# A change to a kernel

A Trainium2 kernel in Tile for eight cores. Each change is traced through the code before it is run; then its result is given, and at the end why.

## The inputs

From the reference program:

~~~python
D_MODEL = 1024
BATCH = 1
SEQ = 1024
DEPTH = 2
CTX_LEN = 256
GRID_W = 64
N_MIXERS = 3
MIXER_POOL = 0
MIXER_ATTN = 1
MIXER_RET = 2
POOL_WINDOWS = (2, 4, 8, 16)
POOL_GROUP = D_MODEL // 4
ATTN_HEADS = 8
ATTN_KV_HEADS = 2
ATTN_HEAD_DIM = D_MODEL // ATTN_HEADS
ATTN_GROUP = ATTN_HEADS // ATTN_KV_HEADS
Q_BLOCK = 128
ROPE_THETA = 10000.0
RET_HEADS = 4
RET_DK = D_MODEL // RET_HEADS
RET_DV = 2 * D_MODEL // RET_HEADS
RET_CHUNK = 128
D_FF = 2816
CONV_WIDTH = 3
EPS = 1e-6
kernel_name = 'hybrid_pool_gqa_retention_convffn_dit'
_drawn_inputs = setup_float32
def setup_float32(seed: int = 0) -> dict:
    key = jax.random.key(0)
    ks = jax.random.split(key, 22)
    n_pool, n_attn, n_ret = _layer_counts()
    d = D_MODEL
    def nrm(k, shape):
        return jax.random.normal(k, shape, jnp.float32)
    def w(k, shape, fan_in, gain=1.0):
        return nrm(k, shape) * (gain * fan_in ** -0.5)
    def ones_noise(k, shape):
        return 1.0 + 0.05 * nrm(k, shape)
    decay_base = jnp.asarray(np.log(2.0 ** (5 + np.arange(RET_HEADS)) - 1.0).astype(np.float32))
    return {
        'x': nrm(ks[0], (BATCH, SEQ, d)),
        'c': nrm(ks[1], (BATCH, d)),
        'ctx': nrm(ks[2], (BATCH, CTX_LEN, d)),
        'c_ctx': nrm(ks[3], (d,)),
        'ada_w': w(ks[4], (DEPTH, d, 6 * d), d, 0.5),
        'ada_b': 0.01 * nrm(ks[5], (DEPTH, 6 * d)),
        'norm_w': ones_noise(ks[6], (DEPTH, 2, d)),
        'pool_w': w(ks[7], (n_pool, 4, POOL_GROUP, POOL_GROUP), POOL_GROUP),
        'pool_b': 0.01 * nrm(ks[8], (n_pool, d)),
        'pool_scale': ones_noise(ks[9], (n_pool, d)),
        'attn_w_qkv': w(ks[10], (n_attn, d, (ATTN_HEADS + 2 * ATTN_KV_HEADS) * ATTN_HEAD_DIM), d),
        'attn_q_gain': ones_noise(ks[11], (n_attn, ATTN_HEAD_DIM)),
        'attn_k_gain': ones_noise(ks[12], (n_attn, ATTN_HEAD_DIM)),
        'attn_w_o': w(ks[13], (n_attn, ATTN_HEADS * ATTN_HEAD_DIM, d), ATTN_HEADS * ATTN_HEAD_DIM),
        'ret_w_in': w(ks[14], (n_ret, d, 2 * RET_HEADS * RET_DK + 2 * RET_HEADS * RET_DV), d),
        'ret_decay_logit': decay_base[None, None, :] + 0.1 * nrm(ks[15], (n_ret, 2, RET_HEADS)),
        'ret_gn_w': ones_noise(ks[16], (n_ret, RET_HEADS * RET_DV)),
        'ret_w_out': w(ks[17], (n_ret, RET_HEADS * RET_DV, d), RET_HEADS * RET_DV),
        'ffn_w_up': w(ks[18], (DEPTH, d, 2 * D_FF), d),
        'ffn_conv_w': w(ks[19], (DEPTH, CONV_WIDTH, 2 * D_FF), CONV_WIDTH),
        'ffn_conv_b': 0.01 * nrm(ks[20], (DEPTH, 2 * D_FF)),
        'ffn_w_down': w(ks[21], (DEPTH, D_FF, d), D_FF),
    }
def setup_float32(seed=0):
    import zlib
    import numpy as np
    out = dict(_drawn_inputs(seed))
    spreads = {}
    factors = {'ctx': 8.0,
     'c_ctx': 3.441,
     'ada_b': 3.839,
     'pool_b': 8.0,
     'pool_scale': 3.914,
     'attn_q_gain': 8.0,
     'attn_k_gain': 8.0,
     'ffn_conv_b': 8.0}
    for name, (base, spread) in spreads.items():
        noise = np.random.default_rng([zlib.crc32(name.encode()), seed]).standard_normal(out[name].shape)
        drawn = base * np.exp(spread * noise) if base else spread * noise
        out[name] = __import__('jax').numpy.asarray(drawn.astype(out[name].dtype))
    for name, factor in factors.items():
        out[name] = (out[name] * factor).astype(out[name].dtype)
    return out
def setup_inputs():
    return {k: jnp.asarray(v).astype(jnp.bfloat16) for k, v in setup_float32(0).items()}
~~~

## The kernel

This version passes the check below. Parts that the changes do not touch are left out, as marked.

~~~python
import numpy as np
import ml_dtypes
import concourse.bass as bass
from concourse import mybir
P = 128
D = 1024
KT = 8
R = 8
G8 = [list(range(8))]
FF = 2816
FS = FF // 8
MT = [(0, 128), (128, 128), (256, 96)]
EPS = 1e-6
WINS = (2, 4, 8, 16)
ACT = mybir.ActivationFunctionType
ALU = mybir.AluOpType
AX = mybir.AxisListType
BF = mybir.dt.bfloat16
F32 = mybir.dt.float32
def input_shard_spec():
    return {}
def _pool_tables():
    def block(s, starts, rows, t0s, n):
        out = np.zeros((R, P, 5, n), np.float32)
        for r in range(R):
            for i in range(n):
                t = t0s[r] + i
                for w, win in enumerate(WINS):
                    lo, hi = max(t - win // 2, 0), min(t + win // 2, s)
                    for u in range(lo, hi):
                        assert 0 <= u - starts[r] < rows
                        out[r, u - starts[r], w, i] += 1.0 / (hi - lo)
                    out[r, t - starts[r], w, i] -= 1.0
                out[r, t - starts[r], 4, i] = 1.0
        return out.reshape(R, P, 5 * n)
    a = block(1024, [56 * r for r in range(R)], 128, [64 * r for r in range(R)], 64)
    b = block(1024, [504 + 56 * r for r in range(R)], 128, [512 + 64 * r for r in range(R)], 64)
    c = block(256, [24 * r for r in range(R)], 88, [32 * r for r in range(R)], 32)
    t = np.concatenate([a, b, c], axis=2)
    return t.reshape(R * P, -1).astype(ml_dtypes.bfloat16)
def _rope_tables():
    inv = 10000.0 ** (-np.arange(0, 64, 2, dtype=np.float32) / 64.0)
    out = np.zeros((R, P, 2, 2, 2, 32), np.float32)
    for r in range(R):
        for p in range(P):
            t = (p // 64) * 512 + 64 * r + p % 64
            for axis, pos in enumerate((t // 64, t % 64)):
                ang = np.float32(pos) * inv
                out[r, p, 0, axis, :, :] = np.cos(ang)[None]
                out[r, p, 1, axis, 0, :] = -np.sin(ang)
                out[r, p, 1, axis, 1, :] = np.sin(ang)
    return out.reshape(R * P, 256)
def kernel(tc, ins, outs):
# ... lines 54 to 59 left out
    pid_act = nc.scalar.partition_id()
    from contextlib import ExitStack, contextmanager
    nb = [0]
    with ExitStack() as es:
        cst = es.enter_context(tc.sbuf_pool(name="cst", bufs=1))
        wp = es.enter_context(tc.sbuf_pool(name="wp", bufs=1))
        wk = es.enter_context(tc.sbuf_pool(name="wk", bufs=1))
        ps = es.enter_context(tc.psum_pool(name="ps", bufs=1))
        pre_es = es.enter_context(ExitStack())
# ... lines 69 to 71 left out
        def strict(*engines):
            traced = nc.cur_bb.bb.instructions
            start = len(traced)
            yield
            traced = nc.cur_bb.bb.instructions
            prev = {}
            for k, i in enumerate(traced):
                if i.engine in engines:
                    if k >= start and i.engine in prev:
                        tc.add_manual_dep(i, prev[i.engine].name, mybir.DependencyInfo(mybir.DependencyClass.NoSync, mybir.DependencyReason.DATA), reason="program order")
                    prev[i.engine] = i
        PE_, DV_, AC_ = mybir.EngineType.PE, mybir.EngineType.DVE, mybir.EngineType.Activation
        ring = {"banks": list(range(8)), "i": 0}
        def set_ring(banks):
            ring["banks"], ring["i"] = banks, 0
        def bank(shape, dt=F32, at=None):
            if at is None:
                at = ring["banks"][ring["i"] % len(ring["banks"])]
                ring["i"] += 1
            nb[0] += 1
            return ps.tile(shape, dt, name=f"bk{nb[0]}", offset=2048 * at)
        sp, ac = nc.sync, nc.scalar
        def after(later, earlier):
            tc.add_manual_dep(later.ins, earlier.ins.name, mybir.DependencyInfo(mybir.DependencyClass.Sync, mybir.DependencyReason.DATA), reason="load order")
        rows_c = pre.tile([16, P], BF, name="rows_c")
        sp.dma_start(out=rows_c[0:8, :], in_=ins["c"][0].rearrange("(k p) -> k p", p=P))
        ac.dma_start(out=rows_c[8:16, :], in_=ins["c_ctx"].rearrange("(k p) -> k p", p=P))
        ident = cst.tile([P, P], BF, name="ident")
        ac.dma_start(out=ident[:], in_=id_d[:, :])
        wa0 = pre.tile([P, KT, 640], BF, name="wa0")
        for c0, cn in ((0, 384), (384, 256)):
            sp.dma_start(
                out=wa0[:, :, c0 : c0 + cn],
                in_=ins["ada_w"][0][:, bass.ds(pid_sp * 640 + 1024 + c0, cn)].rearrange("(k p) n -> p k n", p=P),
            )
        xsc = pre.tile([P, D], BF, name="xsc")
        ac.dma_start(out=xsc[0:88, :], in_=ctx[0, bass.ds(pid_act * 24, 88), :])
        ptab = pre.tile([P, 800], BF, name="ptab")
        ac.dma_start(out=ptab[:], in_=pt_d[bass.ds(pid_act * P, P), :])
        xs0 = pre.tile([P, D], BF, name="xs0")
        ac.dma_start(out=xs0[:], in_=x[0, bass.ds(pid_act * 56, 128), :])
        rows1 = pre.tile([P, P], BF, name="rows1")
        sp.dma_start(out=rows1[0:96, :], in_=ins["ada_b"].rearrange("l (t p) -> (l t) p", p=P))
        sp.dma_start(out=rows1[96:128, :], in_=ins["norm_w"].rearrange("l j (t p) -> (l j t) p", p=P))
        rows2 = pre.tile([16, P], BF, name="rows2")
        sp.dma_start(out=rows2[0:8, :], in_=ins["pool_b"].rearrange("l (t p) -> (l t) p", p=P))
        sp.dma_start(out=rows2[8:16, :], in_=ins["pool_scale"].rearrange("l (t p) -> (l t) p", p=P))
        xs1 = pre.tile([P, D], BF, name="xs1")
        ac.dma_start(out=xs1[:], in_=x[0, bass.ds(pid_act * 56 + 504, 128), :])
        pw = pre.tile([P, 4, 2, 256], BF, name="pw")
        sp.dma_start(out=pw[:], in_=ins["pool_w"][0].rearrange("g (k p) n -> p g k n", p=P))
        rowsv = pre.tile([16, FS], BF, name="rowsv")
        for av in range(2):
            sp.dma_start(out=rowsv[8 * av : 8 * av + 6, :], in_=ins["ffn_conv_w"].rearrange("l q f -> (l q) f")[:, bass.ds(pid_sp * FS + av * FF, FS)])
            sp.dma_start(out=rowsv[8 * av + 6 : 8 * av + 8, :], in_=ins["ffn_conv_b"][:, bass.ds(pid_sp * FS + av * FF, FS)])
        wup = [wp.tile([P, KT, 2, FS], BF, name="wup0"), None]
        wdn = [wp.tile([P, 3, D], BF, name=f"wdn{l}") for l in range(2)]
        wqkv = wp.tile([P, KT, 1536], BF, tag="wq", name="wqkv")
        wo = wp.tile([P, KT, D], BF, tag="wo", name="wo")
        wa1 = wp.tile([P, KT, 768], BF, tag="wx", name="wa1")
        def load_up(l):
            r = []
            for av in range(2):
                r.append(sp.dma_start(
                    out=wup[l][:, :, av, :],
                    in_=ins["ffn_w_up"][l][:, bass.ds(pid_sp * FS + av * FF, FS)].rearrange("(k p) n -> p k n", p=P),
                ))
            return r
        def load_dn(l):
            return [
                sp.dma_start(
                    out=wdn[l][:, 0:2, :],
                    in_=ins["ffn_w_down"][l][bass.ds(pid_sp * FS, 256), :].rearrange("(i p) n -> p i n", p=P),
                ),
                sp.dma_start(out=wdn[l][0:96, 2, :], in_=ins["ffn_w_down"][l][bass.ds(pid_sp * FS + 256, 96), :]),
            ]
        ones = cst.tile([P, P], BF, name="ones")
        nc.vector.memset(ones[:], 1.0)
        ulat = cst.tile([P, 6, 1026], BF, name="ulat")
        uctx = cst.tile([P, 6, 258], BF, name="uctx")
        cvw = cst.tile([P, 3, 16], F32, name="cvw")
        nc.vector.memset(cvw[:], 0.0)
        ss = cst.tile([P, 3], F32, name="ss")
        nc.vector.memset(ss[:], 1.0)
        mhalf = cst.tile([P, 8], F32, name="mhalf")
        nc.vector.memset(mhalf[:], -0.5)
        rs = cst.tile([P, 3], F32, name="rs")
        I32 = mybir.dt.int32
        ROOT = float(D) ** 0.5
        def rsqrt(y, src, c1, c0, np_, n, tag):
            hv = wk.tile([P, 64], F32, tag="nr_h" + tag, bufs=2, name="hv")
            t = wk.tile([P, 64], F32, tag="nr_t" + tag, bufs=2, name="nt")
            w = wk.tile([P, 64], F32, tag="nr_w" + tag, bufs=2, name="nw")
            h_, t_, w_ = hv[0:np_, 0:n], t[0:np_, 0:n], w[0:np_, 0:n]
            nc.vector.tensor_scalar(h_, src, 0.5 * c1, 0.5 * c0, ALU.mult, ALU.add)
            nc.vector.tensor_scalar(y.bitcast(I32), h_.bitcast(I32), -0.5, float(0x5F3759DF - (1 << 22)), ALU.mult, ALU.add)
            nc.vector.tensor_tensor(t_, y, y, ALU.mult)
            nc.vector.tensor_tensor(t_, t_, h_, ALU.mult)
            nc.vector.scalar_tensor_tensor(w_, t_, 5.0 / 3.0, t_, ALU.subtract, ALU.mult)
            nc.vector.scalar_tensor_tensor(y, w_, 1.25, y, ALU.add, ALU.mult)
        def pw_rsqrt(y, src, c0, np_, n):
            nc.gpsimd.tensor_scalar(src, src, c0, None, ALU.add)
            nc.gpsimd.tensor_tensor(y, src, mhalf[0:np_, 0:n], ALU.pow)
        def gather(dst, src, pat, stream, sizes=None):
            with tc.collective(replica_groups=G8, shared_outs=[dst], sems=1, stream=stream) as cc:
                inc = cc.remote_dma_broadcast_einops(dst, src, remote_sem=cc.sems[0], repeat=pat, sizes=sizes)
                cc.wait_inc(cc.sems[0], inc, acquire=[dst])
        def alltoall(dst, src, pat, stream):
            with tc.collective(replica_groups=G8, shared_outs=[dst], sems=1, stream=stream) as cc:
                inc = cc.remote_dma_broadcast_einops(dst, src, remote_sem=cc.sems[0], rearrange=pat)
                cc.wait_inc(cc.sems[0], inc, acquire=[dst])
        def bc(ap2, n):
            return ap2.unsqueeze(2).to_broadcast([P, 8, n])
        def col(ap, b):
            return ap[:, :, 1 if b == 2 else 0]
        th = pre.tile([16, P], F32, name="th")
        nc.scalar.activation(th[:], rows_c[:], ACT.Tanh, scale=0.5)
        nc.vector.tensor_scalar(th[:], th[:], 0.5, 0.5, ALU.mult, ALU.add)
        sil = pre.tile([16, P], BF, name="sil")
# ... lines 191 to 193 left out
        cT = cst.tile([P, 2, KT], BF, name="cT")
        nc.vector.tensor_copy(cT[:].rearrange("p a b -> p (a b)"), cb[:])
        def ada_mm(wa, nt, nm):
            pa = bank([P, nt, 2])
            for t in range(nt):
                for k in range(KT):
                    nc.tensor.matmul(pa[:, t, :], wa[:, k, t * P : (t + 1) * P], cT[:, :, k], start=(k == 0), stop=(k == KT - 1))
            mine = cst.tile([P, nt, 2], F32, name=nm + "m")
            return mine, nc.vector.tensor_copy(mine[:], pa[:])
        m_0, ev_ada = ada_mm(wa0, 5, "a0")
        e0t = cst.tile([P, R, 5, 2], F32, name="a0e")
# ... lines 205 to 209 left out
        BN = [64, 64, 32]
        hA = [pre.tile([P, 8, n], BF, name=f"hA{b}") for b, n in enumerate(BN)]
        xT = [cst.tile([P, 8, n], F32, name=f"xT{b}") for b, n in enumerate(BN)]
        pps = {}
        def pool1(b, banks):
            xs, kr, n, off = blocks[b]
            scr = pre.tile([P, D], BF, tag="scr", bufs=2, name="scr")
# ... lines 217 to 224 left out
            pts = pre.tile([P, 256], BF, tag="pts", bufs=2, name="pts")
# ... lines 226 to 231 left out
        ORDER = (2, 0, 1)
# ... lines 233 to 240 left out
        v1 = cst.tile([P, P], F32, name="v1")
# ... lines 242 to 244 left out
        v2 = cst.tile([P, 16], F32, name="v2")
# ... lines 246 to 253 left out
        nw15 = cst.tile([P, 4, 8], F32, name="nw15")
        nc.vector.tensor_scalar(nw15[:].rearrange("p a b -> p (a b)"), v1[:, 96:128], 1.5, None, ALU.mult)
        nc.vector.tensor_scalar(nw15[:, 0, :], v1[:, 96:104], ROOT, None, ALU.mult)
        def modA(eng, dst, scv, l, j):
            eng.scalar_tensor_tensor(dst, scv, 1.0, bc(nw15[:, 2 * l + j, :], 2), ALU.add, ALU.mult)
        m0 = cst.tile([P, 40, 2], F32, name="m0")
        A01 = cst.tile([P, 8, 2], F32, name="A01")
        nc.vector.tensor_tensor(m0[:], e0, v1[:, 8:48].unsqueeze(2).to_broadcast([P, 40, 2]), ALU.add)
        modA(nc.vector, A01[:], m0[:, 0:8, :], 0, 0)
        Gs = cst.tile([P, 8, 2], F32, name="Gs")
        Gb = cst.tile([P, 8, 2], F32, name="Gb")
        A02 = cst.tile([P, 8, 2], F32, name="A02")
        B02b = cst.tile([P, 8, 2], BF, name="B02b")
        g02 = cst.tile([P, 8, 2], F32, name="g02")
        nc.gpsimd.tensor_tensor(Gs[:], m0[:, 8:16, :], bc(v2[:, 8:16], 2), ALU.mult)
        nc.gpsimd.tensor_tensor(Gb[:], Gs[:], bc(v2[:, 0:8], 2), ALU.mult)
        def norm_sums(b, sq=None, dts=(0, 8)):
            n = BN[b]
            if sq is None:
                sq = wk.tile([P, 8, 64], BF, tag="sq", bufs=2, name="sq")
            nc.scalar.activation(sq[:, dts[0] : dts[1], 0:n], xT[b][:, dts[0] : dts[1], :], ACT.Square)
            return sq
        def n_xa(b, A):
            xa = wk.tile([P, 8, 64], F32, tag="xa", bufs=2, name="xa")
            nc.gpsimd.tensor_tensor(xa[:, :, 0 : BN[b]], xT[b][:], bc(col(A, b), BN[b]), ALU.mult)
            return xa
        def n_sums(b, A, sq, at=None, pss=None, xa=None):
            n = BN[b]
            if pss is None:
                pss = bank([P, n], at=at)
            for dt in range(8):
                nc.tensor.matmul(pss[:], ones[:], sq[:, dt, 0:n], start=(dt == 0), stop=(dt == 7))
            return pss, xa or n_xa(b, A)
        def n_chain(b, s_):
            n = BN[b]
            rr = wk.tile([P, 64], F32, tag="rr", bufs=2, name="rr")
            rsqrt(rr[:, 0:n], s_[0][:], 1.0 / D, EPS, P, n, "")
            return rr[:, 0:n].unsqueeze(1).to_broadcast([P, 8, n])
        def n_fin(b, s_, rb, h, B=None, eng=None):
            n = BN[b]
            xa = s_[1]
            if B is None:
                return nc.vector.tensor_tensor(h, xa[:, :, 0:n], rb, ALU.mult)
            nc.vector.tensor_tensor(xa[:, :, 0:n], xa[:, :, 0:n], rb, ALU.mult)
            return eng.tensor_tensor(h, xa[:, :, 0:n], bc(col(B, b), n), ALU.add)
        def hbuf(b):
            n = BN[b]
            return wk.tile([P, 8, n], BF, tag=f"h{n}", bufs=2, name="h")
        def exbuf(shape, name):
            return wk.tile(shape, BF, tag="ex", bufs=5, name=name)
        def pool_z(b, at):
            n = BN[b]
            z = bank([P, 8, n], at=at)
            for g in range(4):
                for m in range(2):
                    for k in range(2):
                        nc.tensor.matmul(z[:, 2 * g + m, :], pw[:, g, k, m * P : (m + 1) * P], hA[b][:, 2 * g + k, :], start=(k == 0), stop=(k == 1))
            return z
        def pool_h(b):
            nc.vector.tensor_tensor(hA[b][:], pps[b][:], bc(col(A01, b), BN[b]), ALU.mult)
        def pool_b(b):
            nc.gpsimd.tensor_tensor(xT[b][:], xT[b][:], bc(col(Gb, b), BN[b]), ALU.add)
        def pool_s(b, z):
            n = BN[b]
            tmp = wk.tile([P, 8, 64], F32, tag="tmp", bufs=2, name="tmp")
            nc.vector.tensor_tensor(tmp[:, :, 0:n], z[:], bc(col(Gs, b), n), ALU.mult)
            return tmp
        def pool_x(b, tmp):
            nc.vector.tensor_tensor(xT[b][:], xT[b][:], tmp[:, :, 0 : BN[b]], ALU.add)
        has = {b: exbuf([P, R, 8, BN[b]], "ha") for b in ORDER}
        h2, h0, h1_ = hbuf(2), hbuf(0), hbuf(1)
        def ag(b, h):
            gather(has[b][:], h[:], "R p k f -> S p R k f", f"h{b}")
        with strict(PE_, DV_, AC_):
            pool_h(2)
            z2 = pool_z(2, 0)
# ... lines 330 to 352 left out
        def convcol(l, q, av, i, mp):
            c0 = 8 * av + (3 * l + q if q < 3 else 6 + l)
            return cvw[0:mp, i, c0 : c0 + 1]
        def taps(l, q0, q1):
            return cvw[:].rearrange("p i (a e) -> p i a e", a=2)[:, :, :, q0:q1]
        def up_bias(l, Bb):
            bu = cst.tile([P, 3, 2, 2], F32, name=f"bu{l}")
            bc_ = cst.tile([P, 3, 2, 2], F32, name=f"bc{l}")
            nc.gpsimd.memset(bu[:, 2, :, :], 0.0)
            def mm(n, pb):
                i, av = divmod(n, 2)
                f0, mp = MT[i]
                for k in range(KT):
                    nc.tensor.matmul(pb[0:mp, 0:2], wup[l][:, k, av, f0 : f0 + mp], Bb[:, k, :], start=(k == 0), stop=(k == KT - 1))
            def ev(n, pb):
                i, av = divmod(n, 2)
                mp = MT[i][1]
                nc.vector.tensor_copy(bu[0:mp, i, av, :], pb[0:mp, 0:2])
            def fin():
                nc.vector.tensor_tensor(bc_[:], bu[:], taps(l, 3 * l + 1, 3 * l + 2).to_broadcast([P, 3, 2, 2]), ALU.mult)
                nc.vector.tensor_tensor(bc_[:], bc_[:], taps(l, 6 + l, 7 + l).to_broadcast([P, 3, 2, 2]), ALU.add)
                return bu, bc_
            return mm, ev, fin
        def patch(l, act):
            pr = wk.tile([P, 3, 2, 3], F32, tag="pt_p", bufs=1, name="pt_p")
            uv = ulat[:].rearrange("p (i a) t -> p i a t", a=2)[:, :, :, 511:514]
            pin(nc.vector.tensor_tensor(pr[:], uv, taps(l, 3 * l, 3 * l + 3), ALU.mult))
            r = wk.tile([P, 3, 2], F32, tag="pt_r", bufs=1, name="pt_r")
            pin(nc.vector.tensor_reduce(r[:], pr[:], AX.X, ALU.add))
            pin(nc.vector.tensor_tensor(r[:], r[:], taps(l, 6 + l, 7 + l).squeeze(3), ALU.add))
            yield
            t = wk.tile([P, 3], F32, tag="pt_t", bufs=1, name="pt_t")
            pin(nc.scalar.activation(t[:], r[:, :, 0], ACT.Tanh, scale=0.5))
            yield
            pin(nc.vector.tensor_tensor(r[:, :, 1], r[:, :, 0], r[:, :, 1], ALU.mult))
            pin(nc.vector.scalar_tensor_tensor(act[:, :, 511], t[:], 1.0, r[:, :, 1], ALU.add, ALU.mult))
            yield
        def up(l, b, ha, bu, hook=None, mid={}):
            n = BN[b]
            nt = n * R
            nv = 511 if b == 0 else nt
            ci = 1 if b == 2 else 0
            u, t0 = (uctx, 0) if b == 2 else (ulat, 512 * b)
            act = wk.tile([P, 3, nt], BF, tag=f"act{nt}", bufs=(2 if nt == 512 else 1), name="act")
            nc_ = [None]
            evs = []
            def finish_pair(i, mp, cv):
                tt = wk.tile([P, 512], BF, tag="tt", bufs=2, name="tt")
                nc.scalar.activation(tt[0:mp, 0:nv], cv[0], ACT.Tanh, scale=0.5)
                nc.gpsimd.tensor_tensor(cv[1], cv[0], cv[1], ALU.mult)
                nc.vector.scalar_tensor_tensor(act[0:mp, i, 0:nv], tt[0:mp, 0:nv], 1.0, cv[1], ALU.add, ALU.mult)
            pend = None
            for i, (f0, mp) in enumerate(MT):
                cv = []
                for av in range(2):
                    pu = bank([P, R, n])
                    for k in range(KT):
                        nc.tensor.matmul(pu[0:mp], wup[l][:, k, av, f0 : f0 + mp], ha[:, :, k, :], start=(k == 0), stop=(k == KT - 1))
                    if callable(bu):
                        bu = bu()
                    if (i, av) in mid:
                        mid[(i, av)]()
                    pf = pu[0:mp].rearrange("p r f -> p (r f)")
                    uu = u[0:mp, 2 * i + av, :]
                    evs.append(nc.scalar.activation(uu[:, 1 + t0 : 1 + t0 + nt], pf, ACT.Identity, bias=bu[0][0:mp, i, av, ci : ci + 1]))
                    last = hook if i == 2 and av == 1 else None
                    if last:
                        next(last)
                    c = wk.tile([P, 512], BF, tag=f"cv{av}", bufs=2, name="cv")
                    o = c[0:mp, 0:nv]
                    nc.scalar.activation(o, pf[:, 0:nv], ACT.Identity, bias=bu[1][0:mp, i, av, ci : ci + 1], scale=convcol(l, 1, av, i, mp))
                    if pend is not None and av == 0:
                        finish_pair(*pend)
                    if last:
                        next(last)
                    nc.vector.scalar_tensor_tensor(o, uu[:, t0 : t0 + nv], convcol(l, 0, av, i, mp), o, ALU.mult, ALU.add)
                    if last:
                        next(last)
                    nc.vector.scalar_tensor_tensor(o, uu[:, t0 + 2 : t0 + 2 + nv], convcol(l, 2, av, i, mp), o, ALU.mult, ALU.add)
                    cv.append(o)
                pend = (i, mp, cv)
            finish_pair(*pend)
            return act, evs
        def down(l, b, act, g, cc, sems, rec, dve=(3, 7), hooks={}, late=0, red=None):
            n = BN[b]
            ci = 1 if b == 2 else 0
            part = wk.tile([P, R, 8, n], BF, tag="ex", bufs=5, name="part")
            pys = {}
            def mm(dt, c0, c1):
                py = pys[dt][:].rearrange("p r f -> p (r f)")
                for i, (f0, mp) in enumerate(MT):
                    nc.tensor.matmul(py[:, c0:c1], wdn[l][0:mp, i, dt * P : (dt + 1) * P], act[0:mp, i, c0:c1], start=(i == 0), stop=(i == 2), skip_group_check=bool(late))
            def evac(dt):
                py = pys[dt]
                if dt in dve:
                    nc.vector.tensor_scalar(part[:, :, dt, :], py[:], g[:, dt, ci : ci + 1], None, ALU.mult)
                else:
                    nc.scalar.activation(part[:, :, dt, :], py[:], ACT.Copy, scale=g[:, dt, ci : ci + 1])
            pn = 8 // max(len(sems), 1)
            for dt in range(8):
                pys[dt] = bank([P, R, n])
                if dt < late:
                    mm(dt, 0, 511)
                    if dt == late - 1:
                        for d in range(late):
                            mm(d, 511, 512)
                            evac(d)
                else:
                    mm(dt, 0, R * n)
                    evac(dt)
                if dt in hooks:
                    hooks[dt]()
                if sems and dt % pn == pn - 1:
                    d0 = dt + 1 - pn
                    sem = sems[dt // pn]
                    inc = cc.remote_dma_broadcast_einops(rec[:, :, d0 : dt + 1, :], part[:, :, d0 : dt + 1, :], remote_sem=sem, rearrange="R p S d f -> S p R d f")
                    cc.wait_inc(sem, inc, acquire=[rec[:, :, d0 : dt + 1, :]])
            if red is not None:
                with tc.collective(replica_groups=G8, shared_outs=[red[:]], shared_ins=[part[:]], sems=1, stream="rd") as c2:
                    inc = c2.remote_dma_broadcast_einops(red[:], part[:], remote_sem=c2.sems[0], reduce="R p S d f -> S p d f", op=ALU.add)
                    c2.wait_inc(c2.sems[0], inc, acquire=[red[:]], acquire_for_writing=[part[:]])
        def a2a(rec, n, stream):
            return tc.collective(replica_groups=G8, shared_outs=[rec[:]], sems=n, stream=stream)
        def fold(b, rec, dts=(0, 8)):
            d0, d1 = dts
            psum = bank([P, d1 - d0, BN[b]])
            for r in range(R):
                nc.tensor.matmul(psum[:], ident[:], rec[:, r, d0:d1, :], start=(r == 0), stop=(r == R - 1))
            return psum
        def fold_add(b, rec, dts=(0, 8)):
            x_ = xT[b][:, dts[0] : dts[1], :]
            nc.vector.tensor_tensor(x_, x_, fold(b, rec, dts)[:], ALU.add)
        set_ring([0, 1, 2, 3, 4, 5])
        st = {}
        def b1_sums():
            st["s1"] = n_sums(1, A02, st["sq1"], 6)
            rb = n_chain(1, st["s1"])
            n_fin(1, st["s1"], rb, h1_[:])
            ag(1, h1_)
        with strict(PE_, DV_, AC_):
            mm0, ev0, fin0 = up_bias(0, B02b)
            pb0 = bank([P, 6, 2])
            for n in range(6):
                mm0(n, pb0[:, n, :])
            for n in range(6):
                ev0(n, pb0[:, n, :])
            bu0 = fin0()
            z1 = pool_z(1, 6)
            tmp1 = pool_s(1, z1)
            pool_x(1, tmp1)
            st["sq1"] = norm_sums(1)
        with strict(PE_):
            act2, ev2 = up(0, 2, has[2], bu0, mid={(0, 1): b1_sums})
        pre_es.close()
# ... lines 507 to 510 left out
        rope = att.tile([P, 2, P], F32, name="rope")
        gains = att.tile([P, 2, P], BF, name="gains")
        with strict(PE_):
            act0, ev0 = up(0, 0, has[0], bu0)
        l1 = sp.dma_start(out=wa1[:], in_=ins["ada_w"][1][:, bass.ds(pid_sp * 768, 768)].rearrange("(k p) n -> p k n", p=P))
        after(l1, ev0[0])
        for d in (
            sp.dma_start(out=rope[:], in_=rp_d[bass.ds(pid_sp * P, P), :].rearrange("p (a b) -> p a b", a=2)),
            sp.dma_start(out=gains[:, 0, :], in_=ins["attn_q_gain"][:, :].to_broadcast([P, P])),
            sp.dma_start(out=gains[:, 1, :], in_=ins["attn_k_gain"][:, :].to_broadcast([P, P])),
        ):
            after(d, ev0[1])
        for j in (2, 0, 1):
            d = sp.dma_start(out=wqkv[:, :, 512 * j : 512 * j + 512], in_=ins["attn_w_qkv"][0][:, 512 * j : 512 * j + 512].rearrange("(k p) n -> p k n", p=P))
            after(d, ev0[{2: 1, 0: 3, 1: 5}[j]])
        e1t = cst.tile([P, R, 6, 2], F32, name="a1e")
        def ada1():
            m_1, _ = ada_mm(wa1, 6, "a1")
            gather(e1t[:], m_1[:], "R p t c -> S p R t c", "g0")
        with strict(PE_):
            act1, ev1 = up(0, 1, has[1], bu0, hook=patch(0, act0), mid={(0, 0): ada1})
        e1 = e1t[:].rearrange("p r t c -> p (r t) c")
        for j in range(2):
            l2 = sp.dma_start(out=wo[:, :, 512 * j : 512 * j + 512], in_=ins["attn_w_o"][0][:, 512 * j : 512 * j + 512].rearrange("(k p) n -> p k n", p=P))
            after(l2, ev1[2 * j])
        m1 = cst.tile([P, 48, 2], F32, name="m1")
        nc.gpsimd.tensor_tensor(m1[:], e1, v1[:, 48:96].unsqueeze(2).to_broadcast([P, 48, 2]), ALU.add)
        A11 = cst.tile([P, 8, 2], F32, name="A11")
        A12 = cst.tile([P, 8, 2], F32, name="A12")
        for A_, c0, j in ((A11, 8, 0), (A12, 32, 1)):
            nc.gpsimd.tensor_scalar(A_[:], m1[:, c0 : c0 + 8, :], 1.0, None, ALU.add)
            nc.gpsimd.tensor_tensor(A_[:], A_[:], bc(nw15[:, 2 + j, :], 2), ALU.mult)
        g11 = m1[:, 16:24, :]
        B11 = m1[:, 0:8, :]
        B12b = cst.tile([P, 8, 2], BF, name="B12b")
        nc.gpsimd.tensor_copy(B12b[:], m1[:, 24:32, :])
        g12 = cst.tile([P, 8, 2], F32, name="g12")
        nc.gpsimd.tensor_scalar(g12[:], m1[:, 40:48, :], 0.5, None, ALU.mult)
        wup[1] = wp.tile([P, KT, 2, FS], BF, tag="wx", name="wup1")
        cosq = att.tile([P, 2, P], F32, name="cosq")
        sinq = att.tile([P, 2, P], F32, name="sinq")
# ... lines 552 to 558 left out
        identf = att.tile([P, P], F32, name="identf")
        nc.gpsimd.tensor_copy(identf[:], ident[:])
        onesf = att.tile([P, P], F32, name="onesf")
        nc.gpsimd.memset(onesf[:], 1.0)
        h1 = att.tile([P, 8, 128], BF, name="h1")
        h1c = att.tile([P, 8, 32], BF, name="h1c")
        kl = att.tile([P, 256], BF, name="kl")
        vl = att.tile([P, 256], BF, name="vl")
        kc = att.tile([P, 64], BF, name="kc")
        kcA = att.tile([P, R, 64], BF, name="kcA")
        vc = att.tile([32, 256], BF, name="vc")
        vcA = att.tile([P, 2, 256], BF, name="vcA")
        qT = att.tile([P, 2, 8, 64], BF, name="qT")
        def q_sums(pq, np_, nh):
            sq = att.tile([P, P], F32, tag="qsq", bufs=1, name="qsq")
            s = att.tile([P, 8], F32, tag="qs", bufs=2, name="qs")
            for h in range(nh):
                nc.scalar.activation(sq[0:np_, :], pq[:, h * P : (h + 1) * P], ACT.Square, accum_out=s[0:np_, h : h + 1])
            pw_rsqrt(s[0:np_, 4 : 4 + nh], s[0:np_, 0:nh], P * EPS, np_, nh)
            return s
        def q_rope(pq, np_, nh, w, roped, eng=nc.vector):
            t = att.tile([P, 256], F32, tag="qt", bufs=3, name="qt")
            tv = t[0:np_, 0 : nh * P].rearrange("p (h f) -> p h f", h=nh)
            pv = pq.rearrange("p (h f) -> p h f", h=nh)
            if not roped:
                nc.vector.tensor_tensor(tv, pv, gains[0:np_, w, :].unsqueeze(1).to_broadcast([np_, nh, P]), ALU.mult)
                return tv
            nc.vector.tensor_tensor(tv, pv, cosq[0:np_, w, :].unsqueeze(1).to_broadcast([np_, nh, P]), ALU.mult)
            t2 = att.tile([P, 256], F32, tag="qt2", bufs=2, name="qt2")
            p5 = pq.rearrange("p (h a z f) -> p h a z f", h=nh, a=2, z=2)
            t5 = t2[0:np_, 0 : nh * P].rearrange("p (h a z f) -> p h a z f", h=nh, a=2, z=2)
            s4 = sinq[0:np_, w, :].rearrange("p (a z f) -> p a z f", a=2, z=2)
            for hf in range(2):
                nc.vector.tensor_tensor(t5[:, :, :, hf, :], p5[:, :, :, 1 - hf, :], s4[:, :, hf, :].unsqueeze(1).to_broadcast([np_, nh, 2, 32]), ALU.mult)
            eng.tensor_tensor(t[0:np_, 0 : nh * P], t[0:np_, 0 : nh * P], t2[0:np_, 0 : nh * P], ALU.add)
            return tv
        def q_pool(tv, s):
            o = att.tile([P, 256], BF, tag="qo", bufs=4, name="qo")
            nc.gpsimd.tensor_tensor(o[:].rearrange("p (h f) -> p h f", h=2), tv, s[:, 4:6].unsqueeze(2).to_broadcast([P, 2, P]), ALU.mult)
            return o
        def q_out(tv, s, np_, nh, scale):
            o = att.tile([P, 256], BF, tag="qo", bufs=4, name="qo")
            nc.vector.scalar_tensor_tensor(o[0:np_, 0 : nh * P].rearrange("p (h f) -> p h f", h=nh), tv, scale, s[0:np_, 4 : 4 + nh].unsqueeze(2).to_broadcast([np_, nh, P]), ALU.mult, ALU.mult)
            return o
        def proj(h, np_, c0, cn, at=None):
            p = bank([np_, cn], at=at)
            for k in range(KT):
                nc.tensor.matmul(p[:], h[:, k, :], wqkv[:, k, c0 : c0 + cn], start=(k == 0), stop=(k == KT - 1))
            return p
        def headT(o, np_, nh, at=None):
            t = bank([P, nh, np_], BF, at=at)
            for h in range(nh):
                nc.tensor.transpose(t[:, h, :], o[0:np_, h * P : (h + 1) * P], ident[0:np_, 0:np_])
            return t
        def warm(n, at=None):
            p = bank([P, 512], at=at)
            for k in range(n):
                nc.tensor.matmul(p[:], ident[:], wqkv[:, k % KT, 0:512], start=True, stop=True)
        def ctx_fold():
            nc.vector.tensor_tensor(xT[2][:], xT[2][:], red2[:], ALU.add)
            st["sqc"] = norm_sums(2)
        def ctx_norm():
            s_ = n_sums(2, A11, st["sqc"])
            n_fin(2, s_, n_chain(2, s_), h1c[:], B11, nc.gpsimd)
        RP = float(P) ** 0.5
        kA = vA = None
        with strict(PE_, DV_, AC_, mybir.EngineType.Pool):
            red2 = wk.tile([P, 8, 32], BF, tag="red2", bufs=1, name="red2")
# ... lines 627 to 649 left out
        with strict(PE_, DV_, AC_):
# ... lines 651 to 660 left out
            def q_proj():
                pq.append(proj(h1, P, 256 * len(pq), 256, (4, 0, 6, 7)[len(pq)]))
            with tc.collective(replica_groups=G8, shared_outs=[kcA[:], vcA[:], kA[:], vA[:]], sems=3, stream="h1") as cc:
# ... lines 664 to 670 left out
                i4 = cc.remote_dma_broadcast_einops(kA[:], kl[:], remote_sem=cc.sems[2], repeat="R p f -> S p R f")
                cc.wait_inc(cc.sems[1], i3, acquire=[kcA[:]])
                cc.wait_inc(cc.sems[2], i4, acquire=[kA[:]])
                cc.wait_inc(cc.sems[0], i1 + i2, acquire=[vcA[:], vA[:]])
            def q_norm1(eng=nc.vector):
                j = len(sq_)
                sq_.append(q_sums(pq[j][:], P, 2))
                return q_rope(pq[j][:], P, 2, 0, True, eng)
            def q_norm():
                tv_ = q_norm1()
                return q_out(tv_, sq_[-1], P, 2, 1.0)
            def q_copy(j, tq):
                return nc.scalar.copy(qT[:, :, 2 * j : 2 * j + 2, :], tq[:].rearrange("p h (b t) -> p b h t", b=2))
# ... lines 684 to 692 left out
        U = [dict() for _ in units]
        SS = []
        NA = 7
        def scores(n):
            b, kv, hp = units[n]
            if n < 2:
                SS.append(ps.tile([P, 3072], BF, name=f"S{n}", offset=6144 * n))
            S = SS[n % 2][:].bitcast(F32)
# ... lines 701 to 706 left out
            mx = att.tile([P, 4], F32, tag="mx", bufs=3, name="mx")
# ... lines 708 to 710 left out
        def expo(n):
            u = U[n]
            pr = att.tile([P, 1280], BF, tag="pr", bufs=2, name="pr")
            nc.scalar.activation(pr[:], u["S"][:, 0:1280], ACT.Exp, bias=u["mx"][:, 0:1], accum_out=u["mx"][:, 1:2])
            u["pr"] = pr
        def recip(n):
            u = U[n]
            nc.vector.reciprocal(u["mx"][:, 2:3], u["mx"][:, 1:2])
            dg = att.tile([P, P], F32, tag="dg", bufs=2, name="dg")
            nc.gpsimd.tensor_scalar(dg[:], identf[:], u["mx"][:, 2:3], None, ALU.mult)
            u["dg"] = dg
        bias_mm, bias_ev, bias_fin = up_bias(1, B12b)
        def transp(n):
            u = U[n]
            pT = att.tile([P, 10, P], BF, tag="pT", bufs=2, name="pT")
            pa_ = bank([P, 1024], BF, at=6)
            pa = pa_[:, 0 : NA * P].rearrange("p (a b) -> p a b", a=NA)
            u["spare"] = pa_[:, NA * P : 1024].bitcast(F32)
            pb = SS[n % 2][:, 2560:3072]
            for t in range(NA, 10):
                nc.tensor.transpose(pb[:, (t - NA) * P : (t - NA + 1) * P], u["pr"][:, t * P : (t + 1) * P], ident[:])
            for t in range(NA):
                nc.tensor.transpose(pa[:, t, :], u["pr"][:, t * P : (t + 1) * P], ident[:])
            nc.scalar.copy(pT[:, NA:10, :].rearrange("p a b -> p (a b)"), pb[:, 0 : (10 - NA) * P])
            if n < 6:
                bias_mm(n, u["spare"])
# ... lines 737 to 744 left out
        def pv_div(n):
            U[n]["po"] = bank([P, 2, P], at=7 if n < 7 else 2)
            nc.tensor.matmul(U[n]["po"][:, 1, :], onesf[:], U[n]["dg"][:], start=True, stop=True)
        def pv(n):
            u = U[n]
            b, kv, hp = units[n]
            for q, kt in enumerate(list(range(NA, 10)) + list(range(NA))):
                lv = vA[:, kt, kv * P : (kv + 1) * P] if kt < 8 else vcA[:, kt - 8, kv * P : (kv + 1) * P]
                nc.tensor.matmul(u["po"][:, 0, :], lv, u["pT"][:, kt, :], start=(q == 0), stop=(q == 9))
        def rcopy(n):
            rc = att.tile([P, P], F32, tag="rc", bufs=1, name="rc")
            nc.scalar.copy(rc[:], U[n]["po"][:, 1, :])
            U[n]["rc"] = rc
        def outn(n):
            u = U[n]
            b, kv, hp = units[n]
            nc.vector.tensor_tensor(oTs[b][:, 4 * kv + 2 * hp : 4 * kv + 2 * hp + 2, :].rearrange("p h f -> p (h f)"), u["po"][:, 0, :], u["rc"][:], ALU.mult)
        def oproj(b, at, hs=(0, 8), py=None):
            oT = oTs[b]
            if py is None:
                py = bank([P, 8, 64], at=at)
            for dt in range(8):
                for h in range(*hs):
                    nc.tensor.matmul(py[:, dt, :], wo[:, h, dt * P : (dt + 1) * P], oT[:, h, :], start=(h == 0 and (dt == 0 or hs == (0, 8))), stop=(h == 7), skip_group_check=hs != (0, 8))
            return py
        def oadd(b, py, eng=nc.vector):
            tmp = wk.tile([P, 8, 64], F32, tag="tmp", bufs=2, name="tmp")
            nc.vector.tensor_tensor(tmp[:], py[:], bc(col(g11, b), 64), ALU.mult)
            eng.tensor_tensor(xT[b][:], xT[b][:], tmp[:], ALU.add)
        keep = {}
        s0 = []
        oTs = [att.tile([P, 8, 64], BF, name=f"oT{b}") for b in range(2)]
        has = [exbuf([P, R, 8, 64], "ha") for b in range(2)]
        h0, h1_ = hbuf(0), hbuf(1)
        with tc.collective(replica_groups=G8, shared_outs=[has[0][:], has[1][:]], sems=3, stream="h0") as cc:
            with strict(PE_, DV_, AC_, mybir.EngineType.Pool):
                for d in load_up(1) + load_dn(1):
                    after(d, ev_q)
# ... lines 783 to 793 left out
                def norm0():
                    rb = n_chain(0, s0)
                    for h_, eng in ((0, nc.vector), (1, nc.gpsimd)):
                        k0, k1 = 4 * h_, 4 * h_ + 4
                        eng.tensor_tensor(h0[:, k0:k1, :], s0[1][:, k0:k1, :], rb[:, k0:k1, :], ALU.mult)
                        inc = cc.remote_dma_broadcast_einops(has[0][:, :, k0:k1, :], h0[:, k0:k1, :], remote_sem=cc.sems[h_], repeat="R p k f -> S p R k f")
                        cc.wait_inc(cc.sems[h_], inc, acquire=[has[0][:, :, k0:k1, :]])
                for n in range(8):
                    transp(n)
# ... lines 803 to 815 left out
                        rcopy(n - 1)
                        outn(n - 1)
                    if n == 5:
                        sq0 = norm_sums(0)
                    if n < 7:
                        recip(n + 1)
                pv_div(6)
                pv(6)
                pv_div(7)
                pv(7)
                rcopy(6)
                outn(6)
                py = oproj(1, 0, (0, 6))
                rcopy(7)
                outn(7)
                keep["bu1"] = bias_fin()
                oproj(1, 0, (6, 8), py)
                oadd(1, py)
                sq1 = norm_sums(1)
            set_ring([2, 3, 4, 5, 6, 7, 0, 1])
            def first():
                s1 = n_sums(1, A12, sq1)
                rb = n_chain(1, s1)
                n_fin(1, s1, rb, h1_[:])
                inc = cc.remote_dma_broadcast_einops(has[1][:], h1_[:], remote_sem=cc.sems[2], repeat="R p k f -> S p R k f")
                cc.wait_inc(cc.sems[2], inc, acquire=[has[1][:]])
                return keep["bu1"]
            with strict(PE_):
                act0, _ = up(1, 0, has[0], first)
        with strict(PE_):
            act1, _ = up(1, 1, has[1], keep["bu1"], hook=patch(1, act0))
        fins = [wp.tile([64, R, D], BF, tag=("wq", "wo")[b], name="fin") for b in range(2)]
        fos = [wk.tile([64, D], BF, tag="xa", bufs=2, name="fo") for b in range(2)]
        def final_rows(b, rec, h, nh):
            dn = 8 // nh
            d0 = h * dn
            c0, c1 = d0 * P, (d0 + dn) * P
            xb = wk.tile([P, 8, 64], BF, tag="xb", bufs=2, name="xb")
            nc.vector.tensor_tensor(xb[:, 0:dn, :], xT[b][:, d0 : d0 + dn, :], fold(b, rec, (d0, d0 + dn))[:], ALU.add)
            tf = bank([64, dn, P], BF)
            for dt in range(dn):
                nc.tensor.transpose(tf[:, dt, :], xb[:, dt, :], ident[:])
            nc.scalar.copy(fos[b][:, c0:c1], tf[:].rearrange("p a b -> p (a b)"))
        rec0, rec1 = exbuf([P, R, 8, 64], "rec"), exbuf([P, R, 8, 64], "rec")
        with strict(PE_, DV_, AC_, mybir.EngineType.Pool):
            with tc.collective(replica_groups=G8, shared_outs=[rec0[:], rec1[:], fins[0][:], fins[1][:]], sems=6, stream="r0") as cc:
                down(1, 0, act0, g12, cc, cc.sems[0:1], rec0, dve=(), late=4)
                down(1, 1, act1, g12, cc, cc.sems[1:3], rec1, dve=(1, 3, 5, 7))
                for q, (b, h, nh) in enumerate(((0, 0, 1), (1, 0, 2), (1, 1, 2))):
                    final_rows(b, (rec0, rec1)[b], h, nh)
                    c0, c1 = h * D // nh, (h + 1) * D // nh
                    inc = cc.remote_dma_broadcast_einops(fins[b][:, :, c0:c1], fos[b][:, c0:c1], remote_sem=cc.sems[3 + q], repeat="R p f -> S p R f")
                    cc.wait_inc(cc.sems[3 + q], inc, acquire=[fins[b][:, :, c0:c1]])
                    sp.dma_start(out=out[0, 512 * b : 512 * b + 512, c0:c1].rearrange("(r p) f -> p r f", p=64), in_=fins[b][:, :, c0:c1])
~~~

## The check

Each version is built for the chip and then run in the instruction-level simulator with its race detector on. The run must end, and the outputs must be finite and agree with the reference within bounds. A version can fail by a data race, a semaphore race, a deadlock, NaN or inf, wrong values, a read of memory that it has not written, or a refusal by the build. The simulator fills memory that was never written with NaN and refuses most reads of bytes that still belong to an earlier tile. Tile gives a tile its slot at its first write; tiles of one tag take their slots in the order in which the code first writes them, while other ready work may be reordered; a deadlock over slots is found when the kernel is built.

## Change 1, to the kernel above

~~~diff
--- before.py
+++ after.py
@@ -2,6 +2,7 @@
 import ml_dtypes
 import concourse.bass as bass
 from concourse import mybir
+from concourse.replica_groups import CoreAddress, get_dma_mask_from_physical, logical_to_physical_core_id
 P = 128
 D = 1024
 KT = 8
@@ -433,7 +434,7 @@
                 pend = (i, mp, cv)
             finish_pair(*pend)
             return act, evs
-        def down(l, b, act, g, cc, sems, rec, dve=(3, 7), hooks={}, late=0, red=None):
+        def down(l, b, act, g, cc, sems, rec, dve=(3, 7), hooks={}, late=0, red=None, cuts=None):
             n = BN[b]
             ci = 1 if b == 2 else 0
             part = wk.tile([P, R, 8, n], BF, tag="ex", bufs=5, name="part")
@@ -449,6 +450,7 @@
                 else:
                     nc.scalar.activation(part[:, :, dt, :], py[:], ACT.Copy, scale=g[:, dt, ci : ci + 1])
             pn = 8 // max(len(sems), 1)
+            cuts = cuts or [pn * (q + 1) for q in range(len(sems))]
             for dt in range(8):
                 pys[dt] = bank([P, R, n])
                 if dt < late:
@@ -462,11 +464,11 @@
                     evac(dt)
                 if dt in hooks:
                     hooks[dt]()
-                if sems and dt % pn == pn - 1:
-                    d0 = dt + 1 - pn
-                    sem = sems[dt // pn]
-                    inc = cc.remote_dma_broadcast_einops(rec[:, :, d0 : dt + 1, :], part[:, :, d0 : dt + 1, :], remote_sem=sem, rearrange="R p S d f -> S p R d f")
-                    cc.wait_inc(sem, inc, acquire=[rec[:, :, d0 : dt + 1, :]])
+                if dt + 1 in cuts:
+                    q = cuts.index(dt + 1)
+                    d0 = cuts[q - 1] if q else 0
+                    inc = cc.remote_dma_broadcast_einops(rec[:, :, d0 : dt + 1, :], part[:, :, d0 : dt + 1, :], remote_sem=sems[q], rearrange="R p S d f -> S p R d f")
+                    cc.wait_inc(sems[q], inc, acquire=[rec[:, :, d0 : dt + 1, :]])
             if red is not None:
                 with tc.collective(replica_groups=G8, shared_outs=[red[:]], shared_ins=[part[:]], sems=1, stream="rd") as c2:
                     inc = c2.remote_dma_broadcast_einops(red[:], part[:], remote_sem=c2.sems[0], reduce="R p S d f -> S p d f", op=ALU.add)
@@ -846,24 +848,37 @@
             act1, _ = up(1, 1, has[1], keep["bu1"], hook=patch(1, act0))
         fins = [wp.tile([64, R, D], BF, tag=("wq", "wo")[b], name="fin") for b in range(2)]
         fos = [wk.tile([64, D], BF, tag="xa", bufs=2, name="fo") for b in range(2)]
-        def final_rows(b, rec, h, nh):
-            dn = 8 // nh
-            d0 = h * dn
-            c0, c1 = d0 * P, (d0 + dn) * P
+        def final_out(b, xb, d0, d1, copy):
+            tf = bank([64, d1 - d0, P], BF)
+            for dt in range(d1 - d0):
+                nc.tensor.transpose(tf[:, dt, :], xb[:, dt, :], ident[:])
+            copy(fos[b][:, d0 * P : d1 * P], tf[:].rearrange("p a b -> p (a b)"))
+        def final_rows(b, rec, d0, d1):
             xb = wk.tile([P, 8, 64], BF, tag="xb", bufs=2, name="xb")
-            nc.vector.tensor_tensor(xb[:, 0:dn, :], xT[b][:, d0 : d0 + dn, :], fold(b, rec, (d0, d0 + dn))[:], ALU.add)
-            tf = bank([64, dn, P], BF)
-            for dt in range(dn):
-                nc.tensor.transpose(tf[:, dt, :], xb[:, dt, :], ident[:])
-            nc.scalar.copy(fos[b][:, c0:c1], tf[:].rearrange("p a b -> p (a b)"))
+            nc.vector.tensor_tensor(xb[:, 0 : d1 - d0, :], xT[b][:, d0:d1, :], fold(b, rec, (d0, d1))[:], ALU.add)
+            final_out(b, xb, d0, d1, nc.scalar.copy)
         rec0, rec1 = exbuf([P, R, 8, 64], "rec"), exbuf([P, R, 8, 64], "rec")
-        with strict(PE_, DV_, AC_, mybir.EngineType.Pool):
-            with tc.collective(replica_groups=G8, shared_outs=[rec0[:], rec1[:], fins[0][:], fins[1][:]], sems=6, stream="r0") as cc:
-                down(1, 0, act0, g12, cc, cc.sems[0:1], rec0, dve=(), late=4)
-                down(1, 1, act1, g12, cc, cc.sems[1:3], rec1, dve=(1, 3, 5, 7))
-                for q, (b, h, nh) in enumerate(((0, 0, 1), (1, 0, 2), (1, 1, 2))):
-                    final_rows(b, (rec0, rec1)[b], h, nh)
-                    c0, c1 = h * D // nh, (h + 1) * D // nh
-                    inc = cc.remote_dma_broadcast_einops(fins[b][:, :, c0:c1], fos[b][:, c0:c1], remote_sem=cc.sems[3 + q], repeat="R p f -> S p R f")
-                    cc.wait_inc(cc.sems[3 + q], inc, acquire=[fins[b][:, :, c0:c1]])
-                    sp.dma_start(out=out[0, 512 * b : 512 * b + 512, c0:c1].rearrange("(r p) f -> p r f", p=64), in_=fins[b][:, :, c0:c1])
+        rec = (rec0, rec1)
+        pieces = ((0, 0, 4), (0, 4, 8), (1, 0, 4), (1, 4, 6), (1, 6, 8))
+        with tc.collective(replica_groups=G8, shared_outs=[rec0[:], rec1[:], fins[0][:], fins[1][:]], sems=10, stream="r0") as cc:
+            with strict(PE_, DV_, AC_, mybir.EngineType.Pool):
+                down(1, 0, act0, g12, cc, cc.sems[0:2], rec0, dve=(4, 6), late=4)
+                xb0 = wk.tile([P, 8, 64], BF, tag="xb", bufs=2, name="xb")
+                for r in range(R):
+                    o = xT[0][:, 0:4, :] if r < R - 1 else xb0[:, 0:4, :]
+                    nc.vector.tensor_tensor(o, xT[0][:, 0:4, :], rec0[:, r, 0:4, :], ALU.add)
+                down(1, 1, act1, g12, cc, cc.sems[2:5], rec1, dve=(), hooks={6: lambda: final_out(0, xb0, 0, 4, nc.vector.tensor_copy)}, cuts=[4, 6, 8])
+                for b, d0, d1 in pieces[1:]:
+                    final_rows(b, rec[b], d0, d1)
+            for arm in tc.SwitchCoreId([mybir.EngineType.Pool, mybir.EngineType.SP], n=128):
+                me = arm.logical % R
+                phys = [logical_to_physical_core_id(arm.logical - me + r, arm.node_id_4) for r in range(R)]
+                masks = [get_dma_mask_from_physical(p, phys[0]) for p in phys]
+                root = CoreAddress.from_physical(phys[0])
+                for q, (b, d0, d1) in enumerate(pieces):
+                    cc.remote_dma(fins[b][:, me, d0 * P : d1 * P], fos[b][:, d0 * P : d1 * P], remote_sem=cc.sems[5 + q], pid=root.pnc, routing_id=root.rid, dma_engine_mask=masks[me])
+                if me == 0:
+                    for q, (b, d0, d1) in enumerate(pieces):
+                        cc.wait_inc(cc.sems[5 + q], sum(m.bit_count() for m in masks), acquire=[fins[b][:, :, d0 * P : d1 * P]])
+                    for b, d0, d1 in pieces:
+                        sp.dma_start(out=out[0, 512 * b : 512 * b + 512, d0 * P : d1 * P].rearrange("(r p) f -> p r f", p=64), in_=fins[b][:, :, d0 * P : d1 * P])
~~~

### Trace

1. The hunks in order.
 - Import: three names from `concourse.replica_groups`.
 - `down`: new argument `cuts`, default `[pn * (q + 1) ...]`. The send test becomes `dt + 1 in cuts`; it touches `part`, `rec`, `sems`.
 - `final_rows` splits into `final_out` (transposes, a bank, `fos`, a copy function) and `final_rows` with column bounds `d0, d1`.
 - Tail: the collective has 10 semaphores and now encloses `strict`. Batch 0's first half is summed on VectorE into `xT[0]` and `xb0` (tag "xb"). A hook runs at dt 6 of the second `down`.
 - The gather of `fins` becomes `remote_dma` to a root inside `tc.SwitchCoreId`. Only `me == 0` waits on sems 5..9 and writes `out`.

2. `cuts` for the callers. Two semaphores give pn = 4 and cuts [4, 8]: dt 3 gives q = 0, d0 = 0; dt 7 gives q = 1, d0 = 4. The explicit [4, 6, 8] gives ranges 0:4, 4:6, 6:8 on sems 2, 3, 4. A caller with an empty `sems` has pn = 8 and `cuts or []` gives []; no send is made, and the `red` branch stays as it was. All eight dt columns are sent exactly once.

3. Does the first send of `down(1, 0, ...)` leave before columns 0..3 are evacuated? With `late=4`, dt 0, 1, 2 only run `mm(dt, 0, 511)`. At dt 3 the inner loop runs `mm(d, 511, 512)` and `evac(d)` for d = 0..3, and the test `dt + 1 in cuts` comes after it. The part columns are written before the send reads them. At dt 4 and 6 VectorE evacuates, at 5 and 7 ScalarE.

4. VectorE sum. For r = 0: `xT[0][:, 0:4, :]` plus `rec0[:, 0, 0:4, :]`, written in place in fp32. The middle trip r = 3 does the same. At r = 7 the output is `xb0[:, 0:4, :]`, so all eight partials are added and one bf16 rounding follows. Shapes are [P, 4, 64] on all operands, all in SBUF starting at partition 0. Could `rec0` be read before it lands? `cc.wait_inc(sems[q], inc, acquire=[rec[:, :, d0 : dt + 1, :]])` for q = 0 covers columns 0:4, and Tile orders the reads behind it. The later read `final_rows(0, rec0, 4, 8)` touches only `xT[0][:, 4:8, :]`, which the sum leaves alone.

5. Could the blocking reads close a cycle between cores? On VectorE the eight adds stand behind the evacuations of batch 0 and wait for peers' first halves. A peer's first half needs `act0`, PE and ScalarE evacuations, none of which stands behind the adds. In `down(1, 1)` `dve=()` puts every evacuation on ScalarE. At dt 6 PE transposes `xb0`, which needs only rec0's first half. Sends of `rec1` columns 0:4 come before that, and 4:6 too. No instruction waits on something that stands after it.

6. PSUM and copies in the hook. `bank([64, 4, P], BF)` is 4 * 128 * 2 = 1024 bytes, under one 2 KiB bank. It takes the next ring entry after dt 6's bank, and dt 7 takes the one after. The transposes write bf16, unit step, even runs, each starting at a multiple of 256 bytes; the Trainium skill says such pairs land at their own addresses. VectorE reads bf16 from PSUM and writes `fos[0]` in SBUF, which is legal. For d1 - d0 = 2 the tile is 512 bytes. The fold of two columns is [P, 2, 64] fp32, 512 bytes.

7. Slots. Tag "xb" with two slots holds five tiles: `xb0`, then four. The third's write needs `xb0`'s transposes, already earlier in PE order; the fourth needs the second's transposes, which stand before the fourth's fold on PE. Tag "ex" keeps its six tail users in the same order: `rec0`, `rec1` belong to the collective opened before the `part` tiles, as before, and `has[0]` is free after `up(1, 0, ...)`. `fos` are two tiles of "xa", 2048 bytes each, `fos[0]` first written in the hook and `fos[1]` later.

8. Moving the collective outside `strict`: which order is lost? `strict` only adds NoSync program-order edges to the instructions of its body; data edges come from Tile. Its exit now precedes the switch, so instructions of the arms are not chained. The reads of `fos` in the arms follow the copies by data dependence.

9. The switch. `me = arm.logical % R`; for logical 0..7 the group base is 0 and `phys` lists cores 0..7. Core 0 writes `fins[b][:, 0, ...]`, core 3 slot 3, core 7 slot 7, all in the root: disjoint destinations. The five pieces cover batch 0 as 0:512, 512:1024 and batch 1 as 0:512, 512:768, 768:1024. Each piece has its own semaphore 5..9; sems 0..4 serve `rec`. The count is right for ten.

10. Is the root's wait count consistent? Core r sends each piece with `masks[r]`, and the root expects `sum(m.bit_count() for m in masks)`, one increment per engine named. The Trainium skill describes completion as one increment per participating engine, which agrees in kind, though not specifically for masked remote DMAs. With 64 partitions any power-of-two engine count divides the rows. A partial sum cannot meet the wait, since the wait needs the whole total.

11. Could the root's `fins` be written while `wqkv` or `wo` are still read there? `fins` are in `shared_outs` of the collective, whose readiness covers remote writers; they take the tags "wq" and "wo" as before. The sends are all issued inside that `with`. Nothing later reuses `fos`.

12. Do other cores need `out`? Formerly each core gathered all rows and wrote the whole `out`; now only `me == 0` does. No printed line declares an output sharding, and lines 54 to 59 are left out. If every core's copy were compared, seven would be unwritten. Inputs are replicated (`input_shard_spec` returns {}), so a replicated result read from core 0 is consistent with the change. This stays the main doubt, and no printed line shows it read elsewhere.

13. Repeated `wait_inc` across the root arms (logical 0, 8, ...): these are alternatives, one taken per core. The Trainium skill does not say how the builder counts across arms.

14. Weighing: the arithmetic, slots, banks and cross-core order close. The riskiest new access is the root's read of `fins` after remote writes from eight cores, closed by `cc.wait_inc(cc.sems[5 + q], sum(...), acquire=...)`. Remaining doubts are unwritten `out` on seven cores and the wait count. The version is expected to pass.

Verdict before the run: it passes the check (chance of passing: 66 in 100).

### Result

The version passed the check.

## Why change 1 passed

A near version read memory that it had not written, or went out of bounds:

~~~text
concourse.bass_interp.WorkerFailure: Worker process crashed during simulation: 3 (exit code 1), 5 (exit code 1), 6 (exit code 1), 7 (exit code 1), 8 (exit code 1)
Worker 3 raised RuntimeError: Attempt to read data for sbuf tensor fin_2189 (id: 282) accessed memory that's potentially conflicting with
- wqkv_145 (line 130, id: 20)
(The other workers' errors are in this exception's `raised`, and on stderr.)
~~~

From that version to this one:

~~~diff
--- before.py
+++ after.py
@@ -871,5 +871,5 @@
                 for b, d0, d1 in pieces[1:]:
                     final_rows(b, rec[b], d0, d1)
-            for arm in tc.SwitchCoreId([mybir.EngineType.Pool], n=128):
+            for arm in tc.SwitchCoreId([mybir.EngineType.Pool, mybir.EngineType.SP], n=128):
                 me = arm.logical % R
                 phys = [logical_to_physical_core_id(arm.logical - me + r, arm.node_id_4) for r in range(R)]
@@ -881,4 +881,4 @@
                     for q, (b, d0, d1) in enumerate(pieces):
                         cc.wait_inc(cc.sems[5 + q], sum(m.bit_count() for m in masks), acquire=[fins[b][:, :, d0 * P : d1 * P]])
-            for b, d0, d1 in pieces:
-                sp.dma_start(out=out[0, 512 * b : 512 * b + 512, d0 * P : d1 * P].rearrange("(r p) f -> p r f", p=64), in_=fins[b][:, :, d0 * P : d1 * P])
+                    for b, d0, d1 in pieces:
+                        sp.dma_start(out=out[0, 512 * b : 512 * b + 512, d0 * P : d1 * P].rearrange("(r p) f -> p r f", p=64), in_=fins[b][:, :, d0 * P : d1 * P])
~~~

The delicate place is who reads `fins`. Only the root's `fins` is filled: every core's `cc.remote_dma(...)` goes to `pid=root.pnc`, so on the other seven cores that SBUF space is never written through `fins` and still holds `wqkv` (tag "wq") or `wo`. Two things keep this right. The `sp.dma_start(out=out[...], in_=fins[b]...)` loop stands under `if me == 0:`, and `mybir.EngineType.SP` is in the switch's engine list, so SP itself branches by core.

The near version switched only Pool and put the output loop after the arms, so every core's SP read `fins`. Its message says so: workers 3, 5, 6, 7 and 8 crashed, and worker 3 reports a read of `fin_2189` that conflicts with `wqkv_145`, the earlier tenant of that tag.

On the root, the rule comes from the tools: `cc.wait_inc`, as called here, holds no engine. Through `acquire=[fins[b][:, :, d0 * P : d1 * P]]` it makes that core's later reads and writes of those columns wait for the count. The output DMAs read exactly those columns in the same arm, so they wait for that arm's sum. Each piece has its own semaphore, 5 to 9, and each sender its own row `me`, so no two pieces share a semaphore and no two senders share a row.

On a chip. No chip run of this version is shown, and a pass in the simulator leaves that open.

The trace in hindsight. Steps 9, 10 and 14 decided it: disjoint rows, one semaphore per piece, and the acquire that orders the root's read. Step 12 rested on left-out lines and on the output check; the pass settles that writing `out` from the root alone is accepted. It saw that only `me == 0` writes, but not that a read of `fins` on the other cores would hit `wqkv` or `wo`, nor why SP joins the switch. Step 13's doubt closes: a dependent inside an arm waits for that arm's count.
Step 7 holds: its six "ex" tiles are the two `has`, `rec0`, `rec1` and two `part`, and the last reader of `has[0]` is `up(1, 0, ...)`. That five slots suffice is settled by the pass.

To carry over. When an all-gather becomes a gather to one root, check that every read of the gathered buffer sits in the root's arm, on an engine listed in the switch, behind an acquire of those bytes; on the other cores the buffer is never written.
